# A change to a kernel

A Trainium2 kernel in raw Bass. Each change is traced through the code before it is run; then its result is given, and at the end why.

## The inputs

From the reference program:

~~~python
D_MODEL = 1024
BATCH = 1
SEQ = 256
DEPTH = 2
CHUNK = 64
HEAD_DIM = 64
A_HEADS = 8
A_WIDTH = A_HEADS * HEAD_DIM
A_LEFT_CHUNKS = 8
A_BAND = (A_LEFT_CHUNKS + 1) * CHUNK
REL_CLIP = 256
POOL_WINDOWS = (2, 4, 8, 16)
POOL_GROUPS = 4
POOL_GROUP_DIM = 128
B_WIDTH = POOL_GROUPS * POOL_GROUP_DIM
C_HEADS = 4
C_QK_WIDTH = C_HEADS * 2 * HEAD_DIM
C_V_DIM = 2 * HEAD_DIM
C_WIDTH = C_HEADS * C_V_DIM
Q_BLOCK = 128
ROPE_THETA = 500000.0
ROPE_DIM = HEAD_DIM // 4
N_BRANCH = 3
IN_SIZES = [A_WIDTH] * 3 + [B_WIDTH] + [C_QK_WIDTH] * 2 + [C_WIDTH] + [D_MODEL] * N_BRANCH
D_IN = sum(IN_SIZES)
N_EXPERTS = 64
TOP_K = 8
N_GROUPS = 8
TOPK_GROUPS = 4
EXPERT_DIM = 256
ROUTED_SCALE = 2.5
DISPATCH_BLOCK = 128
DN_ALPHA = (2 * DEPTH) ** 0.25
DN_BETA = (8 * DEPTH) ** -0.25
LN_EPS = 1e-5
RMS_EPS = 1e-5
kernel_name = "hybrid_chunk_causal_moe_trunk"
_drawn_inputs = setup_inputs
def setup_inputs(seed: int = 0) -> dict:
    key = jax.random.key(seed)
    ks = jax.random.split(key, 24)
    L, D, E, F = DEPTH, D_MODEL, N_EXPERTS, EXPERT_DIM
    def nrm(k, shape, scale):
        return jax.random.normal(k, shape, jnp.float32) * scale
    return {
        "x": nrm(ks[0], (BATCH, SEQ, D), 1.0),
        "w_in": nrm(ks[1], (L, D, D_IN), D ** -0.5),
        "rel_bias": nrm(ks[2], (L, A_HEADS, 2 * REL_CLIP + 1), 0.2),
        "pool_w": nrm(ks[3], (L, POOL_GROUPS, POOL_GROUP_DIM, POOL_GROUP_DIM), POOL_GROUP_DIM ** -0.5),
        "pool_scale": 1.0 + nrm(ks[4], (L, B_WIDTH), 0.05),
        "lambda_q1": nrm(ks[5], (L, HEAD_DIM), 0.1),
        "lambda_k1": nrm(ks[6], (L, HEAD_DIM), 0.1),
        "lambda_q2": nrm(ks[7], (L, HEAD_DIM), 0.1),
        "lambda_k2": nrm(ks[8], (L, HEAD_DIM), 0.1),
        "subln_g": 1.0 + nrm(ks[9], (L, C_V_DIM), 0.05),
        "w_branch_a": nrm(ks[10], (L, A_WIDTH, D), A_WIDTH ** -0.5),
        "w_branch_b": nrm(ks[11], (L, B_WIDTH, D), B_WIDTH ** -0.5),
        "w_branch_c": nrm(ks[12], (L, C_WIDTH, D), C_WIDTH ** -0.5),
        "w_out": nrm(ks[13], (L, D, D), D ** -0.5 * DN_BETA),
        "ln1_g": 1.0 + nrm(ks[14], (L, D), 0.05),
        "ln1_b": nrm(ks[15], (L, D), 0.02),
        "router_w": nrm(ks[16], (L, D, E), D ** -0.5),
        "router_bias": nrm(ks[17], (L, E), 0.01),
        "expert_w_gate_up": nrm(ks[18], (L, E, D, 2 * F), D ** -0.5),
        "expert_w_down": nrm(ks[19], (L, E, F, D), F ** -0.5 * DN_BETA),
        "shared_w_gate_up": nrm(ks[20], (L, D, 2 * F), D ** -0.5),
        "shared_w_down": nrm(ks[21], (L, F, D), F ** -0.5 * DN_BETA),
        "ln2_g": 1.0 + nrm(ks[22], (L, D), 0.05),
        "ln2_b": nrm(ks[23], (L, D), 0.02),
    }
def setup_inputs(seed=0):
    import zlib
    import numpy as np
    out = dict(_drawn_inputs(seed))
    spreads = {}
    factors = {}
    for name, (base, spread) in spreads.items():
        noise = np.random.default_rng([zlib.crc32(name.encode()), seed]).standard_normal(out[name].shape)
        drawn = base * np.exp(spread * noise) if base else spread * noise
        out[name] = __import__('jax').numpy.asarray(drawn.astype(out[name].dtype))
    for name, factor in factors.items():
        out[name] = (out[name] * factor).astype(out[name].dtype)
    return out
~~~

## The kernel

This version passes the check below. Parts that the changes do not touch are left out, as marked.

~~~python
from contextlib import ExitStack
import concourse.bass as bass
from concourse import mybir
F32 = mybir.dt.float32
F32R = mybir.dt.float32r
BF16 = mybir.dt.bfloat16
I32 = mybir.dt.int32
ALU = mybir.AluOpType
ACT = mybir.ActivationFunctionType
AX = mybir.AxisListType.X
P = 128
D = 1024
KD = D // P
S = 256
TT = S // P
L = 2
CHUNK = 64
WIDTH = 512
KW = WIDTH // P
NE = 64
PAIRS = NE // 2
FE = 256
KF = FE // P
SLOTS = 64
ROUNDS = S // SLOTS
GROUPS = 8
TOPK_GROUPS = 4
ROUTED_SCALE = 2.5
ALPHA = (2 * L) ** 0.25
LN_EPS = 1e-5
RMS_EPS = 1e-5
REL_CLIP = 256
NEG = -1e30
POOL_WINDOWS = (2, 4, 8, 16)
ROPE_THETA = 500000.0
ROPE_DIM = 16
CONST = {}
CONST_COLS = 0
for _name, _width in (("ident", P), ("cos", S), ("sin", S), ("rotate", P), ("mask", S), ("iota", SLOTS),
                      ("earlier", GROUPS * GROUPS), ("ones", P), ("ramp", 4 * 16), ("before", P)):
    CONST[_name] = (CONST_COLS, CONST_COLS + _width)
    CONST_COLS += _width
Z_BLOCKS = [("qa", 0), ("ka", 512), ("va", 1024), ("qc", 2048), ("kc", 2560), ("vc", 3072), ("ub", 1536),
            ("ga", 3584), ("ga", 4096), ("gb", 4608), ("gb", 5120), ("gc", 5632), ("gc", 6144)]
BLOCKS = ([("z", b) for b in range(9)] + [("branch", 0)] + [("z", 9), ("z", 10), ("branch", 1)]
          + [("z", 11), ("z", 12), ("branch", 2), ("out", 0), ("out", 1), ("shared_up", 0), ("shared_down", 0)])
NB = len(BLOCKS)
WBUFS = 3
UNITS = 8
def unit(i):
    return i // 4, (i % 4) // 2, i % 2
def plan():
    sc = lambda i: [("scores", i, 0), ("scores", i, 1)]
    tr = lambda i: [("turn", i, j) for j in range(2 if unit(i)[0] == 0 else 1)]
    after = {
        4: sc(0), 5: sc(1), 6: tr(0) + sc(2), 7: [("pv", 0, 0)] + tr(1) + sc(3),
        8: [("pv", 1, 0)] + tr(2) + [("rope", 0, 0), ("rope", 0, 1)], 9: [("pv", 2, 0)] + tr(3),
        10: [("pv", 3, 0), ("rope", 1, 0), ("rope", 1, 1)], 11: sc(4), 12: sc(5), 13: tr(4) + sc(6),
# ... lines 59 to 64 left out
    for u in range(2 * len(Z_BLOCKS)):
        tasks.append(("z", u, 0))
        tasks += after.get(u, [])
    return tasks + [("xt", 1, g) for g in range(4)] + [("router", 0, 0), ("rank", 0, 0)]
PLAN = plan()
NT = len(PLAN)
INDEX = {task: n for n, task in enumerate(PLAN)}
RING = 4
CHUNKS = []
# ... lines 74 to 76 left out
NC = len(CHUNKS)
CHUNK_AT = {c: n for n, c in enumerate(CHUNKS)}
LAST_TASK = [("z", 2 * b + h, 0) if kind == "z" else ("branch", b, 2 * h + 1) for kind, b, h in CHUNKS]
AFTER_TASK = {task: n + WBUFS for n, task in enumerate(LAST_TASK) if n + WBUFS < NC}
def low_tasks():
    at = {}
    for task, n in AFTER_TASK.items():
        first = INDEX[task]
        last = first
        while last + 1 < NT and PLAN[last + 1][0] not in ("z", "branch"):
            last += 1
        inside = [PLAN[k] for k in range(first, last + 1) if PLAN[k][0] == "scores" and PLAN[k][2] == 1]
        at[inside[0] if inside else PLAN[last]] = n
    return at
LOW_AT = low_tasks()
assert len(LOW_AT) == len(AFTER_TASK)
BLOCK_OF_Z = {b: n for n, (kind, b) in enumerate(BLOCKS) if kind == "z"}
BLOCK_OF = {(kind, b): n for n, (kind, b) in enumerate(BLOCKS) if kind != "z"}
def build(nc, x, w_in, rel_bias, pool_w, pool_scale, lambda_q1, lambda_k1, lambda_q2, lambda_k2, subln_g,
# ... lines 96 to 98 left out
    with ExitStack() as ctx:
        def sb(name, shape, dt=F32):
            return ctx.enter_context(nc.sbuf_tensor(name, shape, dt))
        def sem(name):
            return ctx.enter_context(nc.semaphore(name))
# ... lines 104 to 109 left out
        subln_sb = sb("subln_sb", [P, L])
        router_sb = sb("router_sb", [P, KD, NE])
        rbias_sb = sb("rbias_sb", [P, L, NE])
        before_b = sb("before_b", [P, P], BF16)
        ones_b = sb("ones_b", [P, P], BF16)
        gate_s = sb("gate_s", [P, 1])
        eps = sb("eps", [P, 2])
        nlam = sb("nlam", [P, L])
        lam_sum = sb("lam_sum", [P, L, 2])
        neg_max = sb("neg_max", [P, 2, 4])
        sums = sb("sums", [P, 2, 4])
        recips = sb("recips", [P, 2, 4])
        stats = sb("stats", [P, 2, 6])
        mean_var = sb("mean_var", [P, TT, 2])
        std = sb("std", [P, TT])
        rstd = sb("rstd", [P, TT])
        sel_b = sb("sel_b", [P, TT, NE], BF16)
        group_s = sb("group_s", [P, TT, GROUPS])
        group_r = sb("group_r", [P, TT, GROUPS])
        wsum = sb("wsum", [P, TT])
        count_f = sb("count_f", [P, 1])
        count_i = sb("count_i", [P, L], I32)
        slot_of = sb("slot_of", [P, TT, ROUNDS * NE])
        gate_f = sb("gate_f", [P, TT, NE])
        gate_parts = sb("gate_parts", [P, TT, NE, 2], F32R)
        turn_pick = sb("turn_pick", [P, TT, P + 8], F32R)
        onehot = sb("onehot", [P, TT, 2 * P], F32R)
        onehot_t = sb("onehot_t", [P, S], F32R)
        hid = sb("hid", [P, FE])
        hid_t = sb("hid_t", [P, KF, P])
        def region(name, size):
            first = (nc.sbuf_base + 31) // 32 * 32
            sb(name, [P, size // 4])
            return lambda n, offset, shape, dt=F32: nc.alloc_sbuf_tensor_at(n, shape, dt, offset=first + offset)
        KB = 1024
        place = region("weights_region", 48 * KB)
        gu_a = place("gu_a", 0, [P, 2, KD, 2 * FE])
        dn_a = place("dn_a", 32 * KB, [P, 2, KF, D])
        w_hi = [place(f"w_hi{n}", 16 * n * KB, [P, KD, S], F32R) for n in range(WBUFS)]
        w_lo = [place(f"w_lo{n}", (16 * n + 8) * KB, [P, KD, S], F32R) for n in range(WBUFS)]
# ... lines 150 to 153 left out
        dn_c = place("dn_c", 0, [P, 2, KF, D])
        score = place("score", 8 * KB, [P, TT, NE])
        choice = place("choice", 8 * KB + 512, [P, TT, NE])
        replaced = place("replaced", 9 * KB, [P, TT, NE])
        sel = place("sel", 9 * KB + 512, [P, TT, NE])
        top = place("top", 10 * KB, [P, TT * GROUPS, 8])
        beats = place("beats", 10 * KB + 512, [P, TT, GROUPS, GROUPS])
        ties = place("ties", 11 * KB, [P, TT, GROUPS, GROUPS])
        sh_silu = place("sh_silu", 12 * KB, [P, KF, S])[:]
        sh_t = place("sh_t", 14 * KB, [P, KF, S])[:]
        arena_at = (nc.sbuf_base + 31) // 32 * 32
        arena = sb("arena", [P, 20480])
        def view(at, *shape, dt=F32):
            size = 1
            for n in shape:
                size *= n
            words = size if dt == F32 else size // 2
            v = arena[:, at:at + words]
            if dt != F32:
                v = v.bitcast(dt)
            if len(shape) == 2:
                v = v.rearrange("p (a b) -> p a b", a=shape[0])
            elif len(shape) == 3:
                v = v.rearrange("p (a b c) -> p a b c", a=shape[0], b=shape[1])
            return v
        gu_b = view(0, 2, KD, 2 * FE)
        dn_b = view(8192, 2, KF, D)
        xg_hi, xg_lo = [nc.alloc_sbuf_tensor_at(name, [P, TT, KD, P], F32R, offset=arena_at + 4 * at)
                        for name, at in (("xg_hi", 12288), ("xg_lo", 14336))]
        xe_t = view(16384, KD, 2 * P)
        y_hi = nc.alloc_sbuf_tensor_at("y_hi", [P, D], F32R, offset=arena_at + 4 * 18432)
        y_lo = nc.alloc_sbuf_tensor_at("y_lo", [P, D], F32R, offset=arena_at + 4 * 19456)
        gu = [gu_a[:], gu_b, ring_w[:].rearrange("p e (k n) -> p e k n", k=KD)]
        dn = [dn_a[:], dn_b, dn_c[:]]
        qa_t, ka_t, va = view(0, KW, S), view(1024, KW, S), view(2048, TT, WIDTH)
        qc_t, kc_t, vc = view(3072, KW, S), view(4096, KW, S), view(5120, TT, WIDTH)
        ub_t = view(6144, KW, S)
        probs = [view(7168, 4, S), view(8192, 4, S)]
        probs_t = view(9216, 4, 2, P)
        yc_t, mixed, pooled = view(11264, KW, S), view(12288, KW, S), view(13312, KW, S)
        bias_rev = view(14336, 8, S)
        yb_t = view(2048, KW, S)
        sig = view(0, KD, S)
        merged = view(18432, KD, S)
        squares, rms = view(7168, KW, S), view(8192, KW, S)
        lam_in = view(12288, L, 4, CHUNK)
        before_in = view(18432, 1, P)[:, 0, :]
        q_t, k_t = [qa_t, qc_t], [ka_t, kc_t]
        part_at = [(16384, 17408), (14336, 15360), (16384, 17408)]
        y_hi_of, y_lo_of = [[nc.alloc_sbuf_tensor_at(f"y{n}_{part}", [P, KW, S], F32R, offset=arena_at + 4 * at[i])
                             for n, at in zip("abc", part_at)] for i, part in enumerate(("hi", "lo"))]
        banks = [ctx.enter_context(nc.psum_tensor(f"bank{n}", [P, 512], F32)) for n in range(8)]
        acc = [[banks[2 * t + h] for h in range(2)] for t in range(TT)]
        bank_shared = acc[0]
        bank_gather, bank_even, bank_odd, bank_t = banks[4:8]
        def const(name):
            a, b = CONST[name]
            return cst[:, a:b]
        ident = const("ident")
        x_in = [sem(f"x_in{t}") for t in range(TT)]
        const_in = sem("const_in")
# ... lines 215 to 249 left out
        sel_ready = sem("sel_ready")
        count_ready = sem("count_ready")
        xg_hi_ready = sem("xg_hi_ready")
        xg_lo_ready = sem("xg_lo_ready")
# ... lines 254 to 259 left out
        gathered = sem("gathered")
        xe_ready = sem("xe_ready")
        up_done = sem("up_done")
        silu_ready = sem("silu_ready")
# ... lines 264 to 272 left out
        combined = sem("combined")
        acc_done = sem("acc_done")
        dve_step = sem("dve_step")
        loads_cleared = sem("loads_cleared")
        def at(l, task):
            n = l * NT + INDEX[task]
            return n, n % RING, n // RING
        def bank(l, task):
            return banks[4 + at(l, task)[1]]
        def wait_task(eng, l, task):
            eng.wait_ge(bank_ready, at(l, task)[0] + 1)
        def wait_evac(eng, l, task):
            _, b, uses = at(l, task)
            eng.wait_ge(bank_free[b], uses + 1)
        def free(ins, l, task):
            ins.then_inc(bank_free[at(l, task)[1]], 1)
        def more_rounds(eng, l):
            eng.wait_ge(count_ready, l + 1)
            most = eng.value_load(count_i[0:1, l:l + 1], min_val=0, max_val=S - 1)
            return eng.snap(most >> 6).with_bounds(min_val=0, max_val=ROUNDS - 1)
        def x_tile(t, j):
            return t[:, 4 * (j % 2):4 * (j % 2) + 4, P * (j // 2):P * (j // 2) + P]
        def chunk_in(n):
            kind, b, h = CHUNKS[n]
            if kind == "z":
                return ring_w[:, BLOCK_OF_Z[b] % 2, :].rearrange("p (k n) -> p k n", k=KD)[:, :, S * h:S * h + S]
            return ring_w[:, BLOCK_OF[kind, b] % 2, :].rearrange("p (k n) -> p k n", k=KW)[:, :, WIDTH * h:WIDTH * h + WIDTH]
        def chunk_part(buffers, n):
            part = buffers[n % WBUFS][:]
            return part if CHUNKS[n][0] == "z" else part.rearrange("p (k a) n -> p k (a n)", k=KW)
        HALVES = PAIRS // 2
        SIX, LONG = 6, 4
        SHORT_FROM = 2 + SIX * LONG
        IN_LONG = SHORT_FROM // 3 + 1
        assert SHORT_FROM % 3 == 2 and SHORT_FROM % 2 == 0 and SHORT_FROM < PAIRS
        def short_steps(more):
            return more * HALVES + (HALVES - SHORT_FROM // 2)
        def loads_before(l, shorts, slot):
            return l * (IN_LONG - 1) if slot == 2 else l * IN_LONG + shorts
        def norm_std(act, l, which, t):
            act.wait_ge(var_ready, TT * (2 * l + which) + t + 1)
            nc.scalar.activation(std[:, t:t + 1], mean_var[:, t, 1:2], ACT.Sqrt,
                                 bias=eps[:, 0:1]).then_inc(std_ready, 1)
        def load_ln(eng, l, which):
            g, b = ((ln1_g, ln1_b), (ln2_g, ln2_b))[which]
            eng.dma_start(ln_gb[:, 0, :], g[l].partition_broadcast(P)).then_inc(ln_in, 16)
            eng.dma_start(ln_gb[:, 1, :], b[l].partition_broadcast(P)).then_inc(ln_in, 16)
        def load_bias(eng, l):
            head = 2 * REL_CLIP + 1
            rows = bass.AP(tensor=rel_bias.tensor, offset=rel_bias.offset + l * 8 * head + REL_CLIP - P + 1,
                           ap=[[1, P], [head, 8], [1, S]])
            eng.dma_start(bias_rev, rows).then_inc(bias_in, 16)
        def load_params(eng, l):
            eng.dma_start(router_sb[:], router_w[l].rearrange("(p k) e -> p k e", k=KD)).then_inc(params_in, 16)
            eng.dma_start(pool_w_sb[:], pool_w[l].rearrange("g c d -> c g d")).then_inc(params_in, 16)
        block = ctx.enter_context(nc.Block())
        @block.sync
        def _(sp):
# ... lines 331 to 333 left out
            def load_block(l, n):
# ... lines 335 to 338 left out
                if bl >= 0:
                    if BLOCKS[before][0] in ("z", "branch"):
                        sp.wait_ge(w_lo_ready, NC * bl + CHUNK_AT[*BLOCKS[before], 1] + 1)
                    elif BLOCKS[before][0] == "shared_up":
                        sp.wait_ge(shared_up_done, 2 * (bl + 1))
                    elif BLOCKS[before][0] == "out":
                        sp.wait_ge(h_ready, 2 * TT * bl + TT * (BLOCKS[before][1] + 1))
                    else:
                        sp.wait_ge(shared_down, bl + 1)
# ... lines 348 to 367 left out
            def load_up(l, slot, pair, experts=(0, 2)):
                if slot == 2 and experts == (0, 2):
                    for e in range(2):
                        load_up(l, slot, pair, (e, e + 1))
                    return
                a, b = experts
                sp.dma_start(gu[slot][:, a:b], expert_w_gate_up[l, bass.ds(2 * pair + a, b - a)]
                             .rearrange("e (p k) n -> p e k n", k=KD)).then_inc(gu_in[slot], 16)
            def load_down(l, slot, pair):
                sp.dma_start(dn[slot], expert_w_down[l, bass.ds(2 * pair, 2)]
                             .rearrange("e (p k) n -> p e k n", k=KF)).then_inc(dn_in[slot], 16)
            def load_after(l, slot, pair, used):
                sp.wait_ge(up_done, used)
                sp.sem_inc(loads_cleared, 1)
                load_up(l, slot, pair)
                sp.wait_ge(y_done, 2 * used)
                sp.sem_inc(loads_cleared, 1)
                load_down(l, slot, pair)
            def load_consts():
                sp.dma_start(cst[:, P:], consts[:, P:CONST["before"][0]]).then_inc(const_in, 16)
                sp.dma_start(before_in, consts[:, CONST["before"][0]:]).then_inc(const_in, 16)
            def load_smalls():
                for l in range(L):
                    for n, vec in enumerate((lambda_q1, lambda_k1, lambda_q2, lambda_k2)):
                        sp.dma_start(lam_in[:, l, n, :], vec[l].partition_broadcast(P)).then_inc(small_in, 16)
                    sp.dma_start(rbias_sb[:, l, :], router_bias[l].partition_broadcast(P)).then_inc(small_in, 16)
                    with nc.allow_non_contiguous_dma(reason="a few hundred words, once"):
                        sp.dma_start(pool_s_sb[:, l], pool_scale[l].rearrange("(g p) -> p g", p=P)).then_inc(small_in, 16)
                        sp.dma_start(subln_sb[:, l:l + 1], subln_g[l].rearrange("(p a) -> p a", a=1)).then_inc(small_in, 16)
# ... lines 397 to 441 left out
        def _(pool):
            for l in range(L):
                pool.wait_ge(bias_in, 16 * (l + 1))
                pool.memset(bias_rev[0:CHUNK, :, 0:CHUNK], NEG).then_inc(bias_masked, 1)
                for task in PLAN:
# ... lines 447 to 451 left out
                    W = P * (qt + 1)
# ... lines 453 to 458 left out
                    else:
                        ins.then_inc(scaled, 1)
                        pool.wait_ge(scaled, l * 4 + i - 3)
                        pool.tensor_tensor(p[:, 0::2, :], p[:, 0::2, :], p[:, 1::2, :], ALU.add).then_inc(probs_ready, 1)
        @block.scalar
        def _(act):
            def split_high(l, n):
                kind, b, h = CHUNKS[n]
                block = BLOCK_OF_Z[b] if kind == "z" else BLOCK_OF[kind, b]
                if (l, n) == (0, 0):
                    act.wait_ge(first_in, 16)
                elif h == 0 or (l, n) == (0, 1):
                    act.wait_ge(block_in[block % 2], 16 * (l * (NB // 2) + block // 2 + 1))
                nc.scalar.copy(chunk_part(w_hi, n), chunk_in(n)).then_inc(w_hi_ready, 1)
            start = 0
            for l in range(L):
                for task in PLAN:
# ... lines 476 to 528 left out
                    elif kind == "router":
                        wait_task(act, l, task)
                        free(nc.scalar.activation(score[:], b[:, 0:TT * NE].rearrange("p (t e) -> p t e", t=TT),
                                                  ACT.Exp, scale=-1.0), l, task)
                        act.wait_ge(shared_up_done, 2 * l + 1)
# ... lines 534 to 545 left out
                        else:
                            act.wait_ge(yc_ready, 2 * (l + 1))
                            wait_task(act, l, ("branch", 0, 3))
                        nc.scalar.copy(y_hi_of[n][:], (yb_t, yc_t)[n - 1]).then_inc(y_hi_ready_of[n], 1)
                    if task in AFTER_TASK:
                        if kind == "branch":
                            wait_task(act, l, task)
                        split_high(l, AFTER_TASK[task])
                    if task == ("branch", 2, 3):
                        norm_std(act, l, 0, 0)
                    if task == ("xt", 1, 2):
                        act.wait_ge(ln_done, TT * 2 * l + TT)
                        load_ln(act, l, 1)
                if l + 1 < L:
                    load_params(act, l + 1)
                def gather_out(m, q):
                    act.wait_ge(gathered, 4 * m + q + 1)
                    nc.scalar.copy(xe_t[:, 2 * q:2 * q + 2, :],
                                   bank_gather[:].rearrange("p (c n) -> p c n", c=2)).then_inc(xe_ready, 1)
                def pair_step(n, odd, following=None, last=False):
                    bank_up, bank_other = (bank_even, bank_odd)[::-1 if odd else 1]
                    if last and l + 1 < L:
                        for u in range(WBUFS):
                            split_high(l + 1, u)
                    act.wait_ge(up_done, n + 1)
                    nc.scalar.activation(hid[:], bank_up[:, 0:FE], ACT.Silu).then_inc(silu_ready, 1)
                    if following is not None:
                        for q in range(3):
                            gather_out(following, q)
                    for h in range(2):
                        act.wait_ge(y_done, 2 * n + h + 1)
                        nc.scalar.copy(y_hi[:, 512 * h:512 * h + 512], (bank_other, bank_up)[h][:]).then_inc(y_hi_ready, 1)
                    if following is not None:
                        gather_out(following, 3)
                for q in range(4):
                    gather_out(start, q)
                for n in range(2):
                    pair_step(2 * start + n, n, start + 1 if n else None)
                with act.Fori(0, LONG) as i:
                    for u in range(SIX):
                        pair_step(2 * start + SIX * i + 2 + u, u % 2,
                                  start + SIX // 2 * i + 2 + u // 2 if u % 2 else None)
                more = more_rounds(act, l)
                with act.Fori(0, short_steps(more) - 1) as i:
                    for u in range(2):
                        pair_step(2 * (i + start) + SHORT_FROM + u, u, i + start + SHORT_FROM // 2 + 1 if u else None)
                start = start + more * HALVES + HALVES
                pair_step(2 * start - 2, 0)
                pair_step(2 * start - 1, 1, last=True)
# ... lines 595 to 599 left out
        def _(dve):
            steps = [0]
            def step(ins):
                ins.then_inc(dve_step, 1)
                steps[0] += 1
            def settle():
                dve.wait_ge(dve_step, steps[0])
            v = nc.vector
            def setup():
                dve.wait_ge(x_in[0], 32)
                dve.wait_ge(const_in, 32)
                v.tensor_copy(before_b[:], before_in).then_inc(setup_done, 1)
                v.tensor_copy(ones_b[:], const("ones")).then_inc(setup_done, 1)
                v.tensor_copy(turn_pick[:, :, 4:P + 4], ident.unsqueeze(1).to_broadcast([P, TT, P])).then_inc(setup_done, 1)
                v.memset(eps[:, 0:1], LN_EPS).then_inc(setup_done, 1)
                v.memset(eps[:, 1:2], RMS_EPS).then_inc(setup_done, 1)
                dve.wait_ge(setup_done, 5)
            def first_low():
                dve.wait_ge(w_hi_ready, 1)
                lo, full, hi = chunk_part(w_lo, 0), chunk_in(0), chunk_part(w_hi, 0)
                for c in range(2):
                    cols = slice(P * c, P * c + P)
                    v.tensor_tensor(lo[:, :, cols], full[:, :, cols], hi[:, :, cols].bitcast(F32),
                                    ALU.subtract).then_inc((first_low_ready, w_lo_ready)[c], 1)
            def split_low(l, n):
                dve.wait_ge(w_hi_ready, NC * l + n + 1)
                v.tensor_tensor(chunk_part(w_lo, n), chunk_in(n), chunk_part(w_hi, n).bitcast(F32),
                                ALU.subtract).then_inc(w_lo_ready, 1)
            def lambda_sums():
                dve.wait_ge(small_in, 16 * 7 * L)
                for l in range(L):
                    step(v.tensor_tensor(lam_in[:, l, 0::2, :], lam_in[:, l, 0::2, :], lam_in[:, l, 1::2, :], ALU.mult))
                    step(v.tensor_scalar(subln_sb[:, l:l + 1], subln_sb[:, l:l + 1], 1.0 - lambda_init[l], None, ALU.mult))
                settle()
                for l in range(L):
                    ins = v.tensor_reduce(lam_sum[:, l, :], lam_in[:, l, 0::2, :], AX, ALU.add)
                    if l < L - 1:
                        step(ins)
                ins.then_inc(lam_ready, 1)
            def lambdas():
                dve.wait_ge(lam_exp, 1)
                step(v.tensor_tensor(nlam[:], lam_sum[:, :, 1], lam_sum[:, :, 0], ALU.subtract))
                settle()
                for l in range(L):
                    step(v.tensor_scalar(nlam[:, l:l + 1], nlam[:, l:l + 1], -lambda_init[l], None, ALU.add))
            def norm(l, which):
                k = 2 * l + which
                dve.wait_ge(ln_in, 32 * (k + 1))
                for t in range(TT):
# ... lines 649 to 667 left out
                    v.scalar_tensor_tensor(out=row, in0=row, scalar=rstd[:, t:t + 1], in1=ln_gb[:, 1, :],
                                           op0=ALU.mult, op1=ALU.add).then_inc(ln_done, 1)
            def pool_windows(l):
                wait_evac(dve, l, ("z", 12, 0))
# ... lines 672 to 693 left out
            def route(l):
# ... lines 695 to 724 left out
                out_of = group_r[:].rearrange("p t g -> p (t g)").unsqueeze(2).to_broadcast([P, TT * GROUPS, 8])
                step(v.tensor_tensor(by_group, by_group, out_of, ALU.add))
                settle()
                for t in range(TT):
# ... lines 729 to 736 left out
                settle()
                step(v.tensor_scalar(choice[:], sel[:], 1000.0, -1000.0, ALU.mult, ALU.add))
                settle()
            def ranks(l):
                task = ("rank", 0, 0)
                b = bank(l, task)
                wait_task(dve, l, task)
                step(v.tensor_tensor(slot_of[:, :, 0:NE], b[:, 0:TT * NE].rearrange("p (t e) -> p t e", t=TT), sel[:],
                                     ALU.mult))
                free(v.tensor_reduce(count_f[:], b[:, TT * NE:(TT + 1) * NE], AX, ALU.max), l, task)
                settle()
                step(v.tensor_tensor(slot_of[:, :, 0:NE], slot_of[:, :, 0:NE], choice[:], ALU.add))
                settle()
            def gating(l):
                step(v.tensor_tensor(score[:], score[:], sel[:], ALU.mult))
                settle()
                step(v.tensor_reduce(wsum[:], score[:], AX, ALU.add))
                settle()
                step(v.reciprocal(wsum[:], wsum[:]))
                settle()
                for t in range(TT):
                    step(v.tensor_scalar(gate_f[:, t, :], score[:, t, :], wsum[:, t:t + 1], ROUTED_SCALE,
                                         ALU.mult, ALU.mult))
                settle()
                step(v.tensor_copy(gate_parts[:, :, :, 0], gate_f[:]))
                settle()
                step(v.tensor_tensor(gate_parts[:, :, :, 1], gate_f[:], gate_parts[:, :, :, 0].bitcast(F32), ALU.subtract))
                settle()
            def later_rounds(l):
                wait_evac(dve, l, ("rank", 0, 0))
                v.tensor_scalar(count_i[:, l:l + 1], count_f[:], -1.0, None, ALU.add).then_inc(count_ready, 1)
                for r in range(1, ROUNDS):
                    step(v.tensor_scalar(slot_of[:, :, r * NE:(r + 1) * NE], slot_of[:, :, 0:NE], float(-SLOTS * r), None,
                                         ALU.add))
                settle()
            def slots(col):
                iota = const("iota").unsqueeze(1).unsqueeze(1).to_broadcast([P, TT, 4, SLOTS])
                rank = slot_of[:, :, bass.ds(col, 4)].unsqueeze(3).to_broadcast([P, TT, 4, SLOTS])
                v.tensor_tensor(onehot[:].rearrange("p t (e c) -> p t e c", e=4), rank, iota,
                                ALU.is_equal).then_inc(s_ready, 1)
            def gates(col):
                for u in range(2):
                    v.tensor_copy(turn_pick[:, :, (P + 4) * u:(P + 4) * u + 4].rearrange("p t (e a) -> p t e a", e=2),
                                  gate_parts[:, :, bass.ds(col + 2 * u, 2), :]).then_inc(gates_ready, 1)
            start = 0
            for l in range(L):
                for task in PLAN:
                    kind, i, j = task
                    b = bank(l, task)
                    pair = b[:].rearrange("p (c n) -> p c n", c=2)
                    if kind == "xt" and i == 0:
# ... lines 788 to 802 left out
                    elif kind == "scores":
                        branch, qt, g = unit(i)
                        W = P * (qt + 1)
# ... lines 806 to 849 left out
                    elif kind == "rope":
# ... lines 851 to 860 left out
                        wait_evac(dve, l, task)
                        v.tensor_tensor(raw, plain, turned, ALU.add).then_inc(rope_ready, 1)
                    elif kind == "pool":
                        wait_task(dve, l, task)
# ... lines 865 to 918 left out
                    if task == ("rank", 0, 0):
# ... lines 920 to 923 left out
                        later_rounds(l)
                def pair_step(n, odd, combined_before, following=None, last=False):
                    bank_up, bank_other = (bank_even, bank_odd)[::-1 if odd else 1]
                    dve.wait_ge(slots_turned, n + 1)
                    turned = bank_t[:, 0:TT * (P + 4)].rearrange("p (t n) -> p t n", t=TT)
                    for e in range(2):
                        rows = slice(SLOTS * e, SLOTS * e + SLOTS)
                        at_gate = P * odd + 2 * e
                        ins = v.tensor_reduce(gate_s[rows, :], turned[rows, :, at_gate:at_gate + 2],
                                              mybir.AxisListType.XY, ALU.add)
                    ins.then_inc(gate_s_ready, 1)
                    if following is not None:
                        slots(4 * following)
                        gates(4 * (following & (HALVES - 1)))
                    if last and l + 1 < L:
                        split_low(l + 1, 0)
                        split_low(l + 1, 1)
                    dve.wait_ge(gate_s_ready, n + 1)
                    dve.wait_ge(silu_ready, n + 1)
                    v.scalar_tensor_tensor(out=hid[:], in0=hid[:], scalar=gate_s[:, 0:1], in1=bank_up[:, FE:2 * FE],
                                           op0=ALU.mult, op1=ALU.mult).then_inc(hid_ready, 1)
                    dve.wait_ge(hid_turned, n + 1)
                    v.tensor_copy(hid_t[:], bank_up[:, 0:FE].rearrange("p (k n) -> p k n", k=KF)).then_inc(hid_t_ready, 1)
                    if combined_before is not None:
                        dve.wait_ge(combined, combined_before)
                    v.tensor_copy(onehot_t[:].rearrange("p (t n) -> p t n", t=TT),
                                  turned[:, :, 4 - 4 * odd:P + 4 - 4 * odd]).then_inc(onehot_t_ready, 1)
                    if last and l + 1 < L:
                        split_low(l + 1, 2)
                    for h in range(2):
                        dve.wait_ge(y_hi_ready, 2 * n + h + 1)
                        part = slice(512 * h, 512 * h + 512)
                        v.tensor_tensor(y_lo[:, part], (bank_other, bank_up)[h][:], y_hi[:, part].bitcast(F32),
                                        ALU.subtract).then_inc(y_ready, 1)
# ... lines 958 to 974 left out
        def _(pe):
            mm = nc.tensor.matmul
            def acquire(l, task):
                n, b, uses = at(l, task)
                if uses:
                    pe.wait_ge(bank_free[b], uses)
            def block_ready(l, n):
                pe.wait_ge(block_in[n % 2], 16 * (l * (NB // 2) + n // 2 + 1))
            def slot_of_block(n, k):
                return ring_w[:, n % 2, :].rearrange("p (k n) -> p k n", k=k)
            def route_tile(l, t):
                for g in (2 * t, 2 * t + 1):
                    wait_evac(pe, l, ("xt", 1, g))
                for k in range(KD):
                    ins = mm(bank(l, ("router", 0, 0))[:, NE * t:NE * t + NE], x_t[:, k, P * t:P * t + P],
                             router_sb[:, k, :], start=(k == 0), stop=(k == KD - 1))
                return ins
            def shared_up(half, t):
                weights = slot_of_block(BLOCK_OF["shared_up", 0], KD)
                tokens = slice(P * t, P * t + P)
                for c in range(2):
                    col = FE * half + P * c
                    for k in range(KD):
                        ins = mm(bank_shared[half][:, S * c + P * t:S * c + P * t + P], weights[:, k, col:col + P],
                                 x_t[:, k, tokens], start=(k == 0), stop=(k == KD - 1))
                return ins
            start = shorts = 0
            for l in range(L):
                for task in PLAN:
# ... lines 1004 to 1057 left out
                    elif kind == "scores":
                        branch, qt, g = unit(i)
                        W = P * (qt + 1)
# ... lines 1061 to 1077 left out
                    elif kind == "pv":
# ... lines 1079 to 1081 left out
                        if i in (0, 4):
                            first = 4 if branch == 0 else 10
                            wait_evac(pe, l, ("z", first, 0))
                            wait_evac(pe, l, ("z", first + 1, 0))
                        for m in range(4 if branch == 0 else 2):
                            for kt in range(qt + 1):
# ... lines 1088 to 1111 left out
                    elif kind == "branch":
# ... lines 1113 to 1121 left out
                        for c in range(2):
                            cols = slice(P * (2 * (j % 2) + c), P * (2 * (j % 2) + c) + P)
                            for k in range(KW):
                                for a, w in ((0, 0), (0, 1), (1, 0)):
                                    ins = mm(b[:, S * c:S * c + S], w_parts[a][:, k, cols],
                                             (y_hi_of, y_lo_of)[w][i][:, k, :], start=(k == 0 and a + w == 0),
                                             stop=(k == KW - 1 and a == 1))
                    elif kind == "router":
                        ins = route_tile(l, 1)
                    elif kind == "rank":
                        pe.wait_ge(sel_ready, l + 1)
                        if l == 0:
                            pe.wait_ge(setup_done, 5)
                        mm(b[:, 0:NE], before_b[:], sel_b[:, 0, :], start=True, stop=True)
                        mm(b[:, NE:2 * NE], ones_b[:], sel_b[:, 0, :], start=True, stop=False)
                        mm(b[:, NE:2 * NE], before_b[:], sel_b[:, 1, :], start=False, stop=True)
                        mm(b[:, 2 * NE:3 * NE], ones_b[:], sel_b[:, 0, :], start=True, stop=False)
                        ins = mm(b[:, 2 * NE:3 * NE], ones_b[:], sel_b[:, 1, :], start=False, stop=True)
                    ins.then_inc(bank_ready, 1)
                    if task == ("xt", 1, 1):
                        acquire(l, ("router", 0, 0))
                        route_tile(l, 0)
                        block_ready(l, BLOCK_OF["shared_up", 0])
                        shared_up(0, 0)
                    elif task == ("xt", 1, 3):
                        shared_up(1, 0)
                    elif kind == "router":
                        for half in range(2):
                            shared_up(half, 1).then_inc(shared_up_done, 1)
                def gather(m, q):
                    if q == 0:
                        pe.wait_ge(s_ready, m + 1)
                    if q:
                        pe.wait_ge(xe_ready, 4 * m + q)
                    for c in range(2):
                        k = 2 * q + c
                        for t in range(TT):
                            for part in (xg_hi, xg_lo):
                                ins = mm(bank_gather[:, 2 * P * c:2 * P * c + 2 * P], part[:, t, k, :], onehot[:, t, :],
                                         start=(t == 0 and part is xg_hi), stop=(t == TT - 1 and part is xg_lo))
                    ins.then_inc(gathered, 1)
                def down_shared(t, h):
                    n = BLOCK_OF["shared_down", 0]
                    for k in range(KF):
                        ins = mm(acc[t][h][:], sh_t[:, k, P * t:P * t + P],
                                 ring_w[:, n % 2, D * k + 512 * h:D * k + 512 * h + 512],
                                 start=(k == 0), stop=(k == KF - 1))
                    return ins
                def combine(half, last=False):
                    for t in range(TT):
                        for part in (y_hi, y_lo):
                            ins = mm(acc[t][half][:], onehot_t[:, P * t:P * t + P], part[:, 512 * half:512 * half + 512],
                                     start=False, stop=True, skip_group_check=True)
                        if last:
                            ins.then_inc(acc_done, 1)
                    return ins
                def pair_step(n, m, first, odd, slot, loads, last=False):
                    bank_up, bank_other = (bank_even, bank_odd)[::-1 if odd else 1]
                    cols = slice(P * odd, P * odd + P)
                    pe.wait_ge(gates_ready, 2 * m + 2)
                    if not first:
                        pe.wait_ge(onehot_t_ready, n)
                    for t in range(TT):
                        ins = mm(bank_t[:, (P + 4) * t:(P + 4) * t + P + 4], onehot[:, t, cols],
                                 turn_pick[:, t, 4 * odd:4 * odd + P + 4], start=True, stop=True)
                    ins.then_inc(slots_turned, 1)
                    pe.wait_ge(gu_in[slot], (32 if slot == 2 else 16) * loads)
                    if not first:
                        pe.wait_ge(y_ready, 2 * n - 1)
                    for k in range(KD):
                        if not odd and k % 2 == 0:
                            pe.wait_ge(xe_ready, 4 * m + k // 2 + 1)
                        for e in range(2):
                            ins = mm(bank_up[SLOTS * e:SLOTS * e + SLOTS, :],
                                     xe_t[:, k, P * odd + SLOTS * e:P * odd + SLOTS * e + SLOTS],
                                     gu[slot][:, e, k, :], start=(k == 0), stop=(k == KD - 1))
                    ins.then_inc(up_done, 1)
                    if odd and not last:
                        gather(m + 1, 0)
                    if not first:
                        pe.wait_ge(y_ready, 2 * n)
                        combine(0)
                    pe.wait_ge(hid_ready, n + 1)
                    for k in range(KF):
                        ins = nc.tensor.transpose(bank_up[:, P * k:P * k + P], hid[:, k::KF], ident)
                    ins.then_inc(hid_turned, 1)
                    if odd and not last:
                        gather(m + 1, 1)
                    if not first:
                        combine(1).then_inc(combined, 1)
                    if odd and not last:
                        gather(m + 1, 2)
                    pe.wait_ge(hid_t_ready, n + 1)
                    pe.wait_ge(dn_in[slot], 16 * loads)
                    for h in range(2):
                        for k in range(KF):
                            for e in range(2):
                                ins = mm((bank_other, bank_up)[h][SLOTS * e:SLOTS * e + SLOTS, :],
                                         hid_t[:, k, SLOTS * e:SLOTS * e + SLOTS],
                                         dn[slot][:, e, k, 512 * h:512 * h + 512], start=(k == 0), stop=(k == KF - 1))
                        ins.then_inc(y_done, 1)
                    if odd and not last:
                        gather(m + 1, 3)
                by_bank = {at(l, task)[1]: task for task in PLAN}
# ... lines 1226 to 1239 left out
                with pe.Fori(0, LONG) as i:
                    for u in range(SIX):
                        slot = (2 + u) % 3
                        pair_step(2 * start + SIX * i + 2 + u, start + SIX // 2 * i + 1 + u // 2, False, u % 2, slot,
                                  loads_before(l, shorts, slot) + 2 * i + (2 + u) // 3 + 1)
                more = more_rounds(pe, l)
                with pe.Fori(0, short_steps(more) - 1) as i:
                    for u in range(2):
                        pair_step(2 * (i + start) + SHORT_FROM + u, i + start + SHORT_FROM // 2, False, u, u,
                                  loads_before(l, shorts, u) + i + IN_LONG + 1)
                shorts = shorts + short_steps(more)
                start = start + more * HALVES + HALVES
                for u in range(2):
                    pair_step(2 * start - 2 + u, start - 1, False, u, u, loads_before(l + 1, shorts, u), last=True)
# ... lines 1254 to 1257 left out
def _constants():
    import numpy as np
    c = np.zeros((P, CONST_COLS), np.float32)
    def put(name, value):
        a, b = CONST[name]
        c[:, a:b] = value
    p = np.arange(P)
    half = ROPE_DIM // 2
    inv = np.float32(ROPE_THETA) ** (-np.arange(0, ROPE_DIM, 2, dtype=np.float32) / np.float32(ROPE_DIM))
    ang = np.arange(S, dtype=np.float32)[:, None] * inv[None, :].astype(np.float32)
    cos, sin = np.ones((P, S), np.float32), np.zeros((P, S), np.float32)
    rotate = np.zeros((P, P), np.float32)
    for base in (0, CHUNK):
        for n in range(half):
            for at in (base + n, base + half + n):
                cos[at], sin[at] = np.cos(ang[:, n]), np.sin(ang[:, n])
            rotate[base + half + n, base + n] = -1.0
            rotate[base + n, base + half + n] = 1.0
    put("cos", cos)
    put("sin", sin)
    put("rotate", rotate)
    put("ident", np.eye(P, dtype=np.float32))
    mask = np.zeros((P, S), np.float32)
    mask[:CHUNK, S - CHUNK:] = NEG
    put("mask", mask)
    put("iota", np.arange(SLOTS, dtype=np.float32)[None, :])
    g = np.arange(GROUPS)
    put("earlier", (g[None, :] < g[:, None]).astype(np.float32).reshape(1, -1))
    put("before", (p[:, None] < p[None, :]).astype(np.float32))
    put("ones", 1.0)
    t = np.arange(16)
    put("ramp", np.concatenate([w / np.minimum(t + 1, w) for w in POOL_WINDOWS]).astype(np.float32)[None, :])
    return c
_INS = ["x", "w_in", "rel_bias", "pool_w", "pool_scale", "lambda_q1", "lambda_k1", "lambda_q2", "lambda_k2",
        "subln_g", "w_branch_a", "w_branch_b", "w_branch_c", "w_out", "ln1_g", "ln1_b", "router_w", "router_bias",
        "expert_w_gate_up", "expert_w_down", "shared_w_gate_up", "shared_w_down", "ln2_g", "ln2_b"]
def kernel(**inputs):
    import numpy as _np
    import concourse.bacc as _bacc
    from concourse import mybir as _mybir
    from concourse.bass_utils import run_bass_kernel_spmd as _run
    nc = _bacc.Bacc("TRN2", target_bir_lowering=False, num_devices=1, dynamic_dma_scratch_size=1024)
    arrays, args = {}, []
    for name in _INS:
        a = _np.ascontiguousarray(inputs[name])
        arrays[f"in_{name}"] = a
        args.append(nc.dram_tensor(f"in_{name}", a.shape, _mybir.dt.from_np(a.dtype), kind="ExternalInput").ap())
    table = _constants()
    arrays["in_consts"] = table
    args.append(nc.dram_tensor("in_consts", table.shape, _mybir.dt.from_np(table.dtype), kind="ExternalInput").ap())
    args.append([0.8 - 0.6 * float(_np.exp(-0.3 * l)) for l in range(L)])
    args.append(nc.dram_tensor("out_0", (1, S, D), _mybir.dt.float32, kind="ExternalOutput").ap())
    build(nc, *args)
    r = _run(nc, [arrays], core_ids=[0])
    return r.results[0]["out_0"]
~~~

## The check

Each version is built for the chip and then run in the instruction-level simulator with its race detector on. The run must end, and the outputs must be finite and agree with the reference within bounds. A version can fail by a data race, a semaphore race, a deadlock, NaN or inf, wrong values, a read of memory that it has not written, or a refusal by the build. The simulator fills memory that was never written with NaN and refuses most reads of bytes that still belong to an earlier tile.

## Change 1, to the kernel above

~~~diff
--- before.py
+++ after.py
@@ -22,7 +22,8 @@
 FE = 256
 KF = FE // P
 SLOTS = 64
-ROUNDS = S // SLOTS
+USED = 64
+ROUNDS = -(-S // USED)
 GROUPS = 8
 TOPK_GROUPS = 4
 ROUTED_SCALE = 2.5
@@ -37,7 +38,7 @@
 CONST = {}
 CONST_COLS = 0
 for _name, _width in (("ident", P), ("cos", S), ("sin", S), ("rotate", P), ("mask", S), ("iota", SLOTS),
-                      ("earlier", GROUPS * GROUPS), ("ones", P), ("ramp", 4 * 16), ("before", P)):
+                      ("earlier", GROUPS * GROUPS), ("ones", P), ("ramp", 4 * 16), ("rounds", ROUNDS - 1), ("before", P)):
     CONST[_name] = (CONST_COLS, CONST_COLS + _width)
     CONST_COLS += _width
 Z_BLOCKS = [("qa", 0), ("ka", 512), ("va", 1024), ("qc", 2048), ("kc", 2560), ("vc", 3072), ("ub", 1536),
@@ -128,6 +129,7 @@
         group_r = sb("group_r", [P, TT, GROUPS])
         wsum = sb("wsum", [P, TT])
         count_f = sb("count_f", [P, 1])
+        over = sb("over", [P, ROUNDS - 1])
         count_i = sb("count_i", [P, L], I32)
         slot_of = sb("slot_of", [P, TT, ROUNDS * NE])
         gate_f = sb("gate_f", [P, TT, NE])
@@ -180,7 +182,7 @@
         dn_b = view(8192, 2, KF, D)
         xg_hi, xg_lo = [nc.alloc_sbuf_tensor_at(name, [P, TT, KD, P], F32R, offset=arena_at + 4 * at)
                         for name, at in (("xg_hi", 12288), ("xg_lo", 14336))]
-        xe_t = view(16384, KD, 2 * P)
+        xe_t = view(16384, KD, 4 * USED)
         y_hi = nc.alloc_sbuf_tensor_at("y_hi", [P, D], F32R, offset=arena_at + 4 * 18432)
         y_lo = nc.alloc_sbuf_tensor_at("y_lo", [P, D], F32R, offset=arena_at + 4 * 19456)
         gu = [gu_a[:], gu_b, ring_w[:].rearrange("p e (k n) -> p e k n", k=KD)]
@@ -561,7 +563,7 @@
                 def gather_out(m, q):
                     act.wait_ge(gathered, 4 * m + q + 1)
                     nc.scalar.copy(xe_t[:, 2 * q:2 * q + 2, :],
-                                   bank_gather[:].rearrange("p (c n) -> p c n", c=2)).then_inc(xe_ready, 1)
+                                   bank_gather[:, 0:8 * USED].rearrange("p (c n) -> p c n", c=2)).then_inc(xe_ready, 1)
                 def pair_step(n, odd, following=None, last=False):
                     bank_up, bank_other = (bank_even, bank_odd)[::-1 if odd else 1]
                     if last and l + 1 < L:
@@ -766,7 +768,7 @@
                 wait_evac(dve, l, ("rank", 0, 0))
                 v.tensor_scalar(count_i[:, l:l + 1], count_f[:], -1.0, None, ALU.add).then_inc(count_ready, 1)
                 for r in range(1, ROUNDS):
-                    step(v.tensor_scalar(slot_of[:, :, r * NE:(r + 1) * NE], slot_of[:, :, 0:NE], float(-SLOTS * r), None,
+                    step(v.tensor_scalar(slot_of[:, :, r * NE:(r + 1) * NE], slot_of[:, :, 0:NE], float(-USED * r), None,
                                          ALU.add))
                 settle()
             def slots(col):
@@ -1157,7 +1159,8 @@
                         k = 2 * q + c
                         for t in range(TT):
                             for part in (xg_hi, xg_lo):
-                                ins = mm(bank_gather[:, 2 * P * c:2 * P * c + 2 * P], part[:, t, k, :], onehot[:, t, :],
+                                picked = onehot[:, t, :].rearrange("p (e s) -> p e s", e=4)[:, :, 0:USED]
+                                ins = mm(bank_gather[:, 4 * USED * c:4 * USED * c + 4 * USED], part[:, t, k, :], picked,
                                          start=(t == 0 and part is xg_hi), stop=(t == TT - 1 and part is xg_lo))
                     ins.then_inc(gathered, 1)
                 def down_shared(t, h):
@@ -1192,8 +1195,8 @@
                         if not odd and k % 2 == 0:
                             pe.wait_ge(xe_ready, 4 * m + k // 2 + 1)
                         for e in range(2):
-                            ins = mm(bank_up[SLOTS * e:SLOTS * e + SLOTS, :],
-                                     xe_t[:, k, P * odd + SLOTS * e:P * odd + SLOTS * e + SLOTS],
+                            first = USED * (2 * odd + e)
+                            ins = mm(bank_up[SLOTS * e:SLOTS * e + USED, :], xe_t[:, k, first:first + USED],
                                      gu[slot][:, e, k, :], start=(k == 0), stop=(k == KD - 1))
                     ins.then_inc(up_done, 1)
                     if odd and not last:
@@ -1280,7 +1283,8 @@
     mask = np.zeros((P, S), np.float32)
     mask[:CHUNK, S - CHUNK:] = NEG
     put("mask", mask)
-    put("iota", np.arange(SLOTS, dtype=np.float32)[None, :])
+    put("iota", np.where(np.arange(SLOTS) < USED, np.arange(SLOTS), 2.0 * S)[None, :])
+    put("rounds", USED * np.arange(1.0, ROUNDS)[None, :])
     g = np.arange(GROUPS)
     put("earlier", (g[None, :] < g[:, None]).astype(np.float32).reshape(1, -1))
     put("before", (p[:, None] < p[None, :]).astype(np.float32))
~~~

### Trace

1. Hunks, in order.
- Constants: `USED = 64` is new and `ROUNDS = -(-S // USED)` replaces `S // SLOTS`.
- `CONST`: a `"rounds"` entry of width `ROUNDS - 1` goes in before `"before"`; column offsets move.
- `over = sb("over", [P, ROUNDS - 1])`: a new SBUF tensor.
- `xe_t` becomes `view(16384, KD, 4 * USED)`.
- `gather_out` (ScalarE) reads `bank_gather[:, 0:8 * USED]`.
- `later_rounds` (VectorE) uses `-USED * r`.
- `gather` (TensorE) uses `picked`, a 3-D view of `onehot`, and `4 * USED` column blocks of `bank_gather`.
- TensorE `pair_step`: a local `first = USED * (2 * odd + e)` indexes `xe_t`; the output rows are `SLOTS * e : SLOTS * e + USED`.
- `_constants`: `iota` through `np.where`, and a `put("rounds", ...)`.

2. Numbers. `-(-256 // 64)` is 4, the same as 256 // 64. `S` is defined above it and `ROUNDS` above the `CONST` loop. `slot_of` stays [128, 2, 256], and the round offsets stay -64, -128 and -192. These have the old values.

3. Constant table. Before the change the columns up to `before` are 128+256+256+128+256+64+64+128+64 = 1344; now they are 1347. `load_consts` copies `consts[:, P:CONST["before"][0]]`, which is 1219 columns, into `cst[:, P:]`. The declaration of `cst` is left out; whether its width is written as `CONST["before"][0]` or `CONST_COLS - P`, both give 1347, since `before` is last and P wide. The tail load `consts[:, CONST["before"][0]:]` is still 128 columns into `before_in`. The number of DMAs on `const_in` stays two, so `dve.wait_ge(const_in, 32)` keeps its meaning. `put("rounds", ...)` broadcasts (1, 3) into (128, 3). With `USED` equal to `SLOTS`, `np.where` yields 0..63 for `iota`.

4. Is `over` read before it is written? No printed line reads or writes it, and the diff adds no use. Likewise no printed line reads `const("rounds")`. Growth is 12 bytes per partition for each, plus padding, so no space sum is called for. `region` rounds its own start to 32 bytes, so `place` offsets follow the shift.

5. Does the gather still fill what ScalarE reads? `picked` is `onehot[:, t, :]` as [128, 4, 64], all 256 columns. Outputs are `bank_gather[:, 0:256]` for c=0 and `[256:512]` for c=1. One instruction writes 256 fp32 columns, inside a 2 KiB bank of 512 as the Trainium skill's PSUM page sets out. `gather_out` reads 0:512 as two blocks of 256 into `xe_t[:, 2q:2q+2, :]`, whose last dim is 256. The rhs is 3-D where the output is 2-D, with equal element counts and unit step; whether the builder wants equal ranks is not shown, so nothing rests on it.

6. Up-projection indices. For odd=0, `first` is 0 then 64; for odd=1 it is 128 then 192. The old start was `P * odd + SLOTS * e`: 0, 64, 128, 192. Output rows are 0:64 and 64:128. Values and partitions match.

7. Is `first` a free name there? The signature is `def pair_step(n, m, first, odd, slot, loads, last=False)`. `first` is already the flag that marks a step with no predecessor. The new assignment rebinds it within the call. `e` is Python 0 and 1 and `odd` is Python 0 or 1 in the printed calls (`u % 2`, `u`), so after the `k` loop `first` is 64 for an even step and 192 for an odd one. Both are truthy.

8. Uses of the flag, in order. Two come before the rebinding and see the argument: `if not first: pe.wait_ge(onehot_t_ready, n)` and `if not first: pe.wait_ge(y_ready, 2 * n - 1)`. Two come after: `if not first: pe.wait_ge(y_ready, 2 * n); combine(0)` and `if not first: combine(1).then_inc(combined, 1)`. Since `not 64` and `not 192` are False, both are dropped from the emitted program in every call, including the bodies of the two `Fori` loops. The combine matmuls, the second `y_ready` wait and the printed increment of `combined` all vanish.

9. Who waits on `combined`? VectorE's `pair_step`: `if combined_before is not None: dve.wait_ge(combined, combined_before)`, ahead of `v.tensor_copy(onehot_t...)`, which increments `onehot_t_ready`. The call lines are left out, but the guard exists to protect `onehot_t` from the preceding combine, so the first step passes None and later ones a positive count.

10. By hand, layer 0.
- n=0: TensorE emits slot turns, up, transposes and downs. VectorE makes `hid`, `hid_t` and `onehot_t` (`onehot_t_ready` = 1), then `y_lo` twice (`y_ready` = 2).
- n=1: TensorE passes `onehot_t_ready >= 1` and `y_ready >= 1`, runs up, skips combine(0), waits `hid_ready >= 2`, transposes, skips combine(1), waits `hid_t_ready >= 2` and runs the downs. VectorE makes `hid` and `hid_t`, then reaches the wait on `combined`, which is 0. It stops before `onehot_t_ready` = 2.
- n=2: TensorE waits `onehot_t_ready >= 2` and stops.
ScalarE then waits at n=2 for `up_done >= 3`. All three are stuck.

11. Could a left-out tail raise `combined`? Printed code puts the remaining combines after both `Fori` loops and the last two `pair_step` calls of the layer, and TensorE does not get past n=2. The `combine(..., last)` path increments `acc_done`, not `combined`. So nothing earlier frees VectorE.

12. Does something else fail before n=2? The dropped `pe.wait_ge(y_ready, 2 * n)` also ordered the reuse of `y_hi` and the even bank after VectorE's read for half 1 of step 0. At n=1 TensorE's down writes to the even bank follow `hid_t_ready >= 2`. That increment belongs to a VectorE instruction issued after that read, and the skill's PSUM page calls this engine's queue strict FIFO. ScalarE's step 1 write of `y_hi` follows `y_done`, behind those downs. A race report here is possible only if the detector ignores that order; the lost increment is certain on every schedule.

13. Forecast: the arithmetic of the change is neutral at `USED = 64`, but reusing the parameter name removes every in-step combine and its `combined` increment. VectorE is expected to wait forever in the second expert pair of layer 0, with TensorE and ScalarE behind it. A race over the lost `y_ready` wait ranks a distant second.

Verdict before the run: it deadlocks (chance of passing: 2 in 100).

### Result

The version deadlocked.

~~~text
DeadlockException: Deadlock detected!
simulate(): machine quiescent with 25 timeline(s) still parked — deadlock:
  core 0 I-220: parked on SemWait { wait: SyncWait { sync_type: semaphore, id: 162, ant_name: Some("up_done"), wait_mode: sem_ge_reg, wait_value: None, wait_reg: Some("SP_tmp_179") }, receive_overhead_ns: 0 }
  core 0 I-2238: parked on SemWait { wait: SyncWait { sync_type: semaphore, id: 173, ant_name: Some("combined"), wait_mode: sem_ge_imm, wait_value: Some(1), wait_reg: None }, receive_overhead_ns: 7 }
  core 0 I-5777: parked on SemWait { wait: SyncWait { sync_type: semaphore, id: 169, ant_name: Some("onehot_t_ready"), wait_mode: sem_ge_reg, wait_value: None, wait_reg: Some("PE_tmp_5774") }, receive_overhead_ns: 29 }
  core 0 I-627: parked on SemWait { wait: SyncWait { sync_type: semaphore, id: 106, ant_name: Some("bias_in"), wait_mode: sem_ge_imm, wait_value: Some(32), wait_reg: None }, receive_overhead_ns: 35 }
[cut]
~~~

## Trying a fix

Steps 7 to 10 found this fault. I-2238 is VectorE parked on `combined` at the immediate 1, the wait before its second `onehot_t` copy; I-5777 is TensorE parked on `onehot_t_ready` by a register. Renaming the local `first` gives the parameter back to `if not first`.

~~~diff
--- before.py
+++ after.py
@@ -1196,6 +1196,6 @@
                             pe.wait_ge(xe_ready, 4 * m + k // 2 + 1)
                         for e in range(2):
-                            first = USED * (2 * odd + e)
-                            ins = mm(bank_up[SLOTS * e:SLOTS * e + USED, :], xe_t[:, k, first:first + USED],
+                            used_at = USED * (2 * odd + e)
+                            ins = mm(bank_up[SLOTS * e:SLOTS * e + USED, :], xe_t[:, k, used_at:used_at + USED],
                                      gu[slot][:, e, k, :], start=(k == 0), stop=(k == KD - 1))
                     ins.then_inc(up_done, 1)
~~~

With `first` untouched, every step after the first emits the `y_ready` wait, `combine(0)`, `combine(1)` and the increment of `combined`, so VectorE can raise `onehot_t_ready` again. The column values stay 0, 64, 128 and 192, and no count or space total moves. The remaining risk is a second fault hidden so far: the 3-D `picked` operand against a 2-D output, which the build has already accepted, or the shifted constant table with its left-out declaration. Both look small. Chance of passing: 94 in 100.

The patched version passed the check.

The run confirms that renaming the local ends the deadlock; the patched version was not run on a chip. The patch cures the fault and gives up nothing of the change. That the stuck wait precedes the second `onehot_t` copy, and that every step after the first emits the combines, rests in part on left-out calls. At `USED` 64 the run tests no smaller value, and no printed line computes with `over` or the `rounds` columns.

## Why change 1 failed

The rule comes from the code: Python evaluates `if not first:` while the instructions are emitted, so assigning to that name changes which instructions exist. Before the change nothing in TensorE's `pair_step` assigned to `first`; the `first` names elsewhere belong to other functions' scopes. The emitted program lacks the increment, so a chip would hang as well (not run).

The trace in hindsight. The forecast was right, and steps 7, 8 and 10 decided it. Recounted: 1344 and 1347 columns, 1219 copied, starts 0, 64, 128, 192; all agree. Step 11 is false in one point: it says that printed code puts the remaining combines after both loops and the last two `pair_step` calls, but after `pair_step` no call of `combine` is printed, so their place was an inference; the parked wait on `combined` shows that nothing raised it in time. Step 9 inferred the `combined_before` values from a guard because the calls are left out; the printed wait value fits that for step 1, the only one that the forecast needs. Step 5 left the 3-D `picked` operand open; the program reached simulation, so the build accepted it, and the patched version passed with it. Step 12's doubt about a race over the lost `y_ready` wait was only ranked possible, and the printed part of the message reports none; the patched version has that wait back.

To carry over. When a change adds a local inside a function that emits instructions, check its name against the parameters and every later use in that function: a rebound flag can silently remove waits and increments from the program.
